# A change to a kernel

A Trainium2 kernel in Tile for eight cores. Each change is traced through the code before it is run; then its result is given, and at the end why.

## The inputs

From the reference program:

~~~python
D_MODEL = 2048
BATCH = 1
SEQ = 256
DEPTH = 2
HEAD_DIM = 128
ROT_DIM = HEAD_DIM // 4
ROPE_THETA = 500000.0
NORM_EPS = 1e-6
D_FF = 4 * D_MODEL
D_PLE = 256
N_A_LAYERS = DEPTH // 2
N_B_LAYERS = DEPTH - N_A_LAYERS
QBLOCK = 128
NEG_INF = -1e30
FORCE_SCORE = 1e9
TINY = 1e-20
DILATED_GROUPS = ((128, 1), (512, 4), (2048, 16))
HEADS_PER_GROUP_A = D_MODEL // (2 * HEAD_DIM)
NSA_HEADS = D_MODEL // HEAD_DIM
NSA_KV_GROUPS = 4
CMP_LEN = 32
CMP_STRIDE = 16
CMP_HIDDEN = 2 * HEAD_DIM
SLC_LEN = 64
SLC_TOP_N = 16
WIN_LEN = 512
N_NSA_BRANCH = 3
kernel_name = "yoco_dilated_nsa_hybrid"
_drawn_inputs = setup_float32
def setup_float32(seed: int = 0) -> dict:
    key = jax.random.key(0)
    ks = jax.random.split(key, 24)
    f32 = jnp.float32
    def nrm(k, shape, fan_in, scale=1.0):
        return jax.random.normal(k, shape, f32) * (scale * fan_in ** -0.5)
    def gain(k, shape):
        return 1.0 + 0.02 * jax.random.normal(k, shape, f32)
    GA = len(DILATED_GROUPS)
    a_in_cols = 3 * GA * HEADS_PER_GROUP_A * HEAD_DIM
    a_out_rows = HEADS_PER_GROUP_A * HEAD_DIM
    b_q_cols = NSA_HEADS * HEAD_DIM + N_NSA_BRANCH * NSA_HEADS
    kv_cols = 6 * NSA_KV_GROUPS * HEAD_DIM
    return {
        "x": jax.random.normal(ks[0], (BATCH, SEQ, D_MODEL), f32),
        "p": jax.random.normal(ks[1], (DEPTH, BATCH, SEQ, D_PLE), f32),
        "a_w_in": nrm(ks[2], (N_A_LAYERS, D_MODEL, a_in_cols), D_MODEL),
        "a_w_out": nrm(ks[3], (N_A_LAYERS, a_out_rows, D_MODEL), a_out_rows),
        "b_w_qg": nrm(ks[4], (N_B_LAYERS, D_MODEL, b_q_cols), D_MODEL),
        "b_w_out": nrm(ks[5], (N_B_LAYERS, NSA_HEADS * HEAD_DIM, D_MODEL), NSA_HEADS * HEAD_DIM),
        "kv_norm_g": gain(ks[6], (D_MODEL,)),
        "w_kv_shared": nrm(ks[7], (D_MODEL, kv_cols), D_MODEL),
        "cmp_pe_k": 0.1 * jax.random.normal(ks[8], (CMP_LEN, HEAD_DIM), f32),
        "cmp_w1_k": nrm(ks[9], (CMP_LEN * HEAD_DIM, CMP_HIDDEN), CMP_LEN * HEAD_DIM),
        "cmp_w2_k": nrm(ks[10], (CMP_HIDDEN, HEAD_DIM), CMP_HIDDEN, 2.0),
        "cmp_pe_v": 0.1 * jax.random.normal(ks[11], (CMP_LEN, HEAD_DIM), f32),
        "cmp_w1_v": nrm(ks[12], (CMP_LEN * HEAD_DIM, CMP_HIDDEN), CMP_LEN * HEAD_DIM),
        "cmp_w2_v": nrm(ks[13], (CMP_HIDDEN, HEAD_DIM), CMP_HIDDEN, 2.0),
        "attn_norm_g": gain(ks[14], (DEPTH, D_MODEL)),
        "mlp_norm_g": gain(ks[15], (DEPTH, D_MODEL)),
        "mlp_w1": nrm(ks[16], (DEPTH, D_MODEL, D_FF), D_MODEL),
        "mlp_w2": nrm(ks[17], (DEPTH, D_FF, D_MODEL), D_FF, 0.5),
        "ple_norm_g": gain(ks[18], (DEPTH, D_MODEL)),
        "ple_w_gate": nrm(ks[19], (DEPTH, D_MODEL, D_MODEL), D_MODEL),
        "ple_w_proj": nrm(ks[20], (DEPTH, D_PLE, D_MODEL), D_PLE, 0.5),
        "final_norm_g": gain(ks[21], (D_MODEL,)),
    }
def setup_float32(seed=0):
    import zlib
    import numpy as np
    out = dict(_drawn_inputs(seed))
    spreads = {}
    factors = {'kv_norm_g': 6.148,
     'cmp_pe_k': 4.098,
     'attn_norm_g': 6.448,
     'mlp_norm_g': 3.634,
     'ple_norm_g': 64.0,
     'final_norm_g': 7.596,
     'cmp_pe_v': 8.0}
    for name, (base, spread) in spreads.items():
        noise = np.random.default_rng([zlib.crc32(name.encode()), seed]).standard_normal(out[name].shape)
        drawn = base * np.exp(spread * noise) if base else spread * noise
        out[name] = __import__('jax').numpy.asarray(drawn.astype(out[name].dtype))
    for name, factor in factors.items():
        out[name] = (out[name] * factor).astype(out[name].dtype)
    return out
def setup_inputs():
    return {k: jnp.asarray(v).astype(jnp.bfloat16) for k, v in setup_float32(0).items()}
~~~

## The kernel

This version passes the check below. Parts that the changes do not touch are left out, as marked.

~~~python
import ml_dtypes
import numpy as np
import concourse.bass as bass
from concourse import mybir
C8 = ("core_a", "core_b", "hbm")
F32 = mybir.dt.float32
BF = mybir.dt.bfloat16
F16 = mybir.dt.float16
ACTF = mybir.ActivationFunctionType
OP = mybir.AluOpType
AX = mybir.AxisListType
ET = mybir.EngineType
NEG = -1e30
EPS = 1e-6
TINY = 1e-20
QS = 128.0 ** -0.5
GELU_C = float(np.sqrt(2.0 / np.pi))
def input_shard_spec():
    col = (None, None, C8)
    return {
        "a_w_out": col,
        "mlp_w1": col,
# ... lines 23 to 35 left out
def _rope_tab(pos):
    inv = (np.float32(500000.0) ** (-np.arange(16, dtype=np.float32) * np.float32(2.0 / 32))).astype(np.float32)
    ang = (pos.astype(np.float32)[:, None] * inv[None, :]).astype(np.float32)
    c, s = np.cos(ang), np.sin(ang)
    return np.concatenate([c, c], 1).astype(np.float32), np.concatenate([-s, s], 1).astype(np.float32)
# ... lines 41 to 54 left out
    def m(t, s, g):
        ok = t >= s
        if g == 0:
            ok = ok & (t - s <= 128)
        elif g == 1:
            ok = ok & ((t - s) % 4 == 0)
        elif g == 2:
            ok = ok & ((t - s) % 16 == 0)
        return np.where(ok, 0.0, NEG)
# ... lines 64 to 98 left out
LOOK = 0.3
OFF_TRI = 768
OFF_OK = 896
OFF_CMP = (898, 914)
A, B = 0, 1
EST = {
# ... lines 105 to 229 left out
    'A53': (1.06, 0.00),
    'B41': (0.37, 1.44),
    'A54': (1.17, 0.00),
    'B42': (0.00, 0.36),
    'A55': (1.36, 0.00),
    'B43': (0.12, 0.43),
    'A56': (1.06, 2.99),
    'B44': (0.53, 2.50),
    'A57': (1.06, 0.00),
    'B45': (1.49, 1.89),
    'A58': (1.06, 0.00),
    'A59': (1.06, 0.00),
    'A60': (1.06, 0.00),
    'B46': (1.16, 0.00),
    'B47': (1.06, 2.23),
    'A61': (1.06, 0.00),
    'A62': (1.06, 0.00),
    'A63': (1.06, 0.00),
    'A64': (1.06, 1.78),
    'B48': (1.06, 0.00),
    'B49': (0.24, 0.00),
    'B50': (1.16, 0.00),
    'B51': (1.06, 0.00),
    'A65': (0.53, 0.50),
    'B52': (1.06, 0.00),
    'A66': (0.53, 0.65),
    'B53': (1.06, 0.00),
    'A67': (0.61, 2.96),
    'B54': (1.06, 0.00),
    'B55': (1.36, 0.00),
    'A68': (1.19, 0.00),
    'A69': (1.06, 4.50),
    'B56': (1.17, 0.79),
    'B57': (1.06, 0.00),
    'B58': (1.06, 0.00),
    'B59': (1.06, 0.00),
    'A70': (0.00, 0.00),
    'A71': (0.00, 0.00),
    'B60': (1.06, 0.00),
    'B61': (1.06, 0.00),
    'B62': (1.06, 0.00),
    'B63': (1.06, 0.00),
    'B64': (1.06, 0.00),
    'B65': (0.53, 2.09),
    'B66': (0.53, 0.98),
    'B67': (0.61, 0.33),
    'B68': (1.14, 0.00),
    'B69': (1.06, 4.50),
    'B70': (0.00, 0.00),
    'B71': (0.00, 0.00),
}
class K:
    def __init__(self, tc, ins, outs, pool, psum):
        self.tc, self.nc, self.ins, self.outs = tc, tc.nc, ins, outs
        self.pool, self.psum = pool, psum
        self.loads = []
        self.n = 0
        self.stage = "head"
        self.tag = "H"
        self.done = {}
        self.fresh = []
        self.wps = None
    def nm(self, s):
        self.n += 1
        return f"{s}_{self.stage}x{self.tag}_{self.n}"
    def ps(self, shape, dt=F32):
        return self.psum.tile(shape, dt, tag="ps", name=self.nm("ps"), bufs=5)
    def ps2(self, shape, dt=F32):
        return self.psum.tile(shape, dt, tag="ps2", name=self.nm("ps2"), bufs=1)
    def sb(self, shape, dt, tag, bufs=1):
        return self.pool.tile(shape, dt, tag=tag, name=self.nm(tag), bufs=bufs)
    def const(self, shape, dt, name):
        return self.pool.tile(shape, dt, tag=name, name=name, bufs=1)
    def ld(self, out, in_, depth=None):
        d = self.nc.sync.dma_start(out=out, in_=in_)
        if depth is not None and len(self.loads) >= depth:
            self.tc.add_manual_dep(
                d.ins, self.loads[-depth].ins.name,
                mybir.DependencyInfo(mybir.DependencyClass.Sync, mybir.DependencyReason.DATA),
                reason="bound the loads in flight")
        self.loads.append(d)
        return d
    def bcast(self, out, in_, pat, a2a=False):
        cc = self.cc
        sem = cc.sems[self.semi]
        self.semi += 1
        kw = {"rearrange": pat} if a2a else {"repeat": pat}
        inc = cc.remote_dma_broadcast_einops(out, in_, remote_sem=sem, **kw)
        return lambda: cc.wait_inc(sem, inc, acquire=[out])
    def warm(self, gap, w=None):
        n = int((0.75 * gap - 0.2) / 0.3)
        w = self.ident if w is None else w
        if n < 1:
            return
        if self.wps is None:
            self.wps = self.psum.tile([128, 4, 128], F32, tag="warm", name="warm_0", bufs=1)
        for _ in range(n):
            self.nc.tensor.matmul(self.wps[:], w, w.unsqueeze(1).to_broadcast([128, 4, 128]), start=True, stop=True)
    def event(self, name, extra=0.0):
        self.fresh.append((name, extra))
def _interleave(k, actors):
    t = 0.0
    live = [dict(name=n, ready=r, rank=p, gen=g, need=(), cls=0, i=0) for n, r, p, g in actors]
    while live:
        cand = []
        for a in live:
            if all(e in k.done for e in a["need"]):
                cand.append((max([t, a["ready"]] + [k.done[e] for e in a["need"]]), a))
        first = min(c[0] for c in cand)
        start, a = min(((s, a) for s, a in cand if s <= first + 0.15), key=lambda c: (c[1]["cls"], c[1]["rank"]))
        end = start + EST.get(f"{a['name']}{a['i']}", (0.0, 0.0))[0]
        for s2, a2 in cand:
            if a2["cls"] < a["cls"] or (a2["cls"] == a["cls"] and a2["rank"] < a["rank"]):
                if s2 < end and s2 - start <= LOOK * (end - s2):
                    start, a = s2, a2
                    end = start + EST.get(f"{a['name']}{a['i']}", (0.0, 0.0))[0]
        k.warm(start - t)
        k.tag = f"{a['name']}{a['i']}"
        a["i"] += 1
        _i0 = k.nc.next_id()
        try:
            r = next(a["gen"])
        except StopIteration:
            live.remove(a)
            r = (0.0, 0.0)
        dur, lat = EST.get(k.tag, r[:2])
        print('LOG',k.tag,k.stage,round(start,2),dur,lat,_i0,k.nc.next_id())
        t = start + dur
        a["ready"] = t + lat
        a["need"] = r[2] if len(r) > 2 else ()
        a["cls"] = r[3] if len(r) > 3 else 0
        for name, extra in k.fresh:
            k.done[name] = t + extra
        k.fresh.clear()
def kernel(tc, ins, outs):
    with (
        tc.sbuf_pool(name="sb", bufs=1) as pool,
        tc.psum_pool(name="ps", bufs=1) as psum,
        tc.manual_schedule(engines={ET.PE, ET.Activation, ET.DVE, ET.SP}),
    ):
        _build(K(tc, ins, outs, pool, psum))
def _build(k):
    tc, nc, ins, outs = k.tc, k.nc, k.ins, k.outs
    mm, tr, act, dve, pl = nc.tensor.matmul, nc.tensor.transpose, nc.scalar, nc.vector, nc.gpsimd
    pid = nc.sync.partition_id()
    pidv = nc.vector.partition_id()
    cf_np, cr_np, cm_np, id_np, pcf_np, pch_np = _tables()
    cf_d, cr_d, cm_d, id_d = (nc.inline_tensor(t, n) for t, n in ((cf_np, "tab_cf"), (cr_np, "tab_cr"), (cm_np, "tab_cm"), (id_np, "tab_id")))
    pcf_d, pch_d = nc.inline_tensor(pcf_np, "tab_pcf"), nc.inline_tensor(pch_np, "tab_pch")
    RB = [[k.const([128, 2080], F16, f"rb{X}{i}") for i in range(3)] for X in range(2)]
    kvrecv = [k.const([128, 24, 128], F16, f"kvr{X}") for X in range(2)]
    strecv = [[k.const([8, 128], F32, f"st{X}{i}") for i in range(2)] for X in range(2)]
    cmprecv = [k.const([128, 8, 32], F32, f"cmpr{X}") for X in range(2)]
    shared = [t[:] for row in RB for t in row] + [t[:] for t in kvrecv + cmprecv] + [t[:] for row in strecv for t in row]
    ident_t = k.const([128, 128], BF, "ident")
    ident = k.ident = ident_t[:]
    gin = k.const([56, 128], BF, "gin")
    x = ins["x"][0]
    xb = [RB[1][1][:, 0:2048].bitcast(BF), RB[1][2][:, 0:2048].bitcast(BF)]
    k.ld(xb[0][:, 0:1024], x[0:128, 0:1024])
    k.ld(ident, id_d[:, :])
    k.ld(gin[0:16, :], ins["attn_norm_g"][0].rearrange("(k p) -> k p", p=128))
    k.ld(xb[0][:, 1024:2048], x[0:128, 1024:2048])
    k.ld(xb[1], x[128:256, :])
    cold = k.const([128, 128], BF, "cold")
    dve.memset(cold[:], 1.0)
    k.warm(3.5, cold[:])
    a_in = ins["a_w_in"][0].rearrange("(k p) c -> p k c", p=128)
    w_in = k.sb([128, 16, 1024], BF, "slotA")
    w_in8 = k.sb([128, 16, 128], BF, "slotD")
    cf = k.const([128, 128], F32, "cf")
    cr = k.const([8, 128], F32, "cr")
    cm = k.const([128, 930], BF, "cm")
    xo = k.sb([128, 2, 256], BF, "htok", 2)
    for kk in range(16):
        k.ld(w_in[:, kk, :], a_in[:, kk, bass.ds(pid * 1024, 1024)])
    k.ld(cf[:], cf_d[:, :])
    k.ld(cm[:], cm_d[:, :])
    for q in range(4):
        k.ld(w_in8[:, 4 * q:4 * q + 4, :], a_in[:, 4 * q:4 * q + 4, bass.ds(pid * 128 + 8192, 128)], 4)
    k.ld(xo[:], x[:, bass.ds(pid * 256, 256)].rearrange("(t p) c -> p t c", p=128), 4)
# ... lines 411 to 414 left out
    DEP = 3
# ... lines 416 to 425 left out
    dve.memset(nhalf[:], -0.5)
    def rstd_col(ss, tag):
        ms = k.sb([128, 1], F32, tag + "ms", 2)
        dve.tensor_scalar(ms[:], ss, 1.0 / 2048, EPS, OP.mult, OP.add)
        r = k.sb([128, 1], F32, tag, 2)
        pl.tensor_tensor(r[:], ms[:], nhalf[:], OP.pow)
        return r
# ... lines 433 to 436 left out
    def gcol(i, c):
        return gT[:, 48 + 2 * i + c:49 + 2 * i + c]
    def bc(ap, shape):
        return ap.to_broadcast(shape)
    xgTh = [k.sb([128, 8, 256], F16, f"part{i}") for i in range(2)]
    for X in range(2):
        for hf in range(2):
# ... lines 444 to 450 left out
            else:
                for j in range(8):
                    act.mul(xgTh[1][:, j, X * 128:(X + 1) * 128], pt[:, j, :], gT[:, 8 + j:9 + j])
    rq = []
    for X in range(2):
        ss = k.sb([128, 1], F32, "ss0", 2)
        junk = k.sb([128, 2048], BF, "slotG")
        act.activation(junk[:], xb[X], ACTF.Square, accum_out=ss[:])
        r = rstd_col(ss[:], f"rq{X}")
        rq.append((r,))
    acc = [[k.ps([128, 4, 128]) for s in range(2)] for X in range(2)]
    def xgl(kk, X):
        return xgTh[kk // 8][:, kk % 8, X * 128:(X + 1) * 128]
    def qkv_mm(kk, X):
        for s in range(2):
            mm(acc[X][s][:], xgl(kk, X), w_in[:, kk, 512 * s:512 * s + 512], start=(kk == 0), stop=(kk == 15))
# ... lines 467 to 476 left out
    W = {}
    def load_w1(L, halves=(0, 1)):
        if 0 in halves:
            W["w1", L] = k.sb([128, 16, 1024], BF, "slotB")
        w1 = W["w1", L]
        s1 = ins["mlp_w1"][L].rearrange("(k p) c -> p k c", p=128)
        for c in halves:
            for q in range(8):
                if L == 0:
                    k.ld(w1[:, 2 * q:2 * q + 2, c * 512:c * 512 + 512], s1[:, 2 * q:2 * q + 2, c * 512:c * 512 + 512], 4)
                else:
                    k.ld(w1[:, 2 * q + c, :], s1[:, 2 * q + c, :], 3)
    def load_w2(L):
        w2 = k.sb([128, 8, 2048], BF, "slotA")
        s2 = ins["mlp_w2"][L].rearrange("(k p) c -> p k c", p=128)
        for q, z in [(i % 8, i // 8) for i in range(16)]:
                k.ld(w2[:, q, z * 1024:(z + 1) * 1024], s2[:, q, z * 1024:(z + 1) * 1024], 4 if L == 0 else 3)
                if L == 0 and q == 7 and z == 0:
                    load_p()
        W["w2", L] = w2
    def load_256(src, key, slot="slotG"):
        w = k.sb([128, 16, 256], BF, slot)
        s = src.rearrange("(k p) c -> p k c", p=128)
        for q in range(4):
            k.ld(w[:, 4 * q:4 * q + 4, :], s[:, 4 * q:4 * q + 4, :], 3)
        W[key] = w
    def load_p():
        t = k.sb([128, 8, 256], BF, "part1")
        W["p"], W["wp"] = [], []
        for L in range(2):
            pi, wp = t[:, 4 * L:4 * L + 2, :], t[:, 4 * L + 2:4 * L + 4, :]
            k.ld(pi, ins["p"][L, 0].rearrange("(t p) c -> p t c", p=128), DEP)
            k.ld(wp, ins["ple_w_proj"][L].rearrange("(k p) c -> p k c", p=128), DEP)
            W["p"].append(pi)
            W["wp"].append(wp)
# ... lines 512 to 539 left out
    def when_both(key, fn):
        cnt[key] = cnt.get(key, 0) + 1
        if cnt[key] == 2:
            fn()
    load_w1(0)
    def rbk(kk):
        o = (kk % 2) * 1024 + (kk // 2) * 128
        return slice(o, o + 128)
    KORD = [2 * r for r in range(8)] + [2 * r + 1 for r in range(8)]
    with tc.collective(replica_groups=[list(range(8))], shared_outs=shared, sems=64) as cc:
        k.cc, k.semi = cc, 0
        H = [dict() for _ in range(2)]
# ... lines 552 to 563 left out
        def vpass():
            for kk in range(16):
                k.stage = "V"
                for X in range(2):
                    mm(vacc[X][:], xgl(kk, X), w_in8[:, kk, :], start=(kk == 0), stop=(kk == 15))
                if kk % 4 == 3:
                    yield (0.53, 0.3)
            for X in range(2):
                act.mul(vtok[X][:, 2, :], vacc[X][:], rq[X][0][:])
            load_w2(0)
            k.event("V", 0.6)
        def fillers():
            yield (0.0, 0.0, ("V", "o0A"))
            k.stage = "fill"
            pt = k.ps([128, 56], BF)
            tr(pt[:], gin[:, :], ident[0:56, 0:56])
            act.copy(gT[:, 16:56], pt[:, 16:56])
            for X in range(2):
                k.stage = "fill"
                pt = k.ps([128, 2, 128], BF)
                for c in range(2):
                    tr(pt[:, c, :], xo[:, X, c * 128:(c + 1) * 128], ident)
                dve.tensor_copy(hT[X][:], pt[:])
                for c in range(2):
                    next_g(X, c, 0)
                k.event("hT" + "AB"[X])
                yield (0.2, 0, ("p_ok",) if X else ("o0B",))
            for L in range(2):
                k.stage = "fill"
                pt = k.ps([128, 2, 256], BF)
                for t in range(2):
                    for c in range(2):
                        tr(pt[:, c, t * 128:(t + 1) * 128], W["p"][L][:, t, c * 128:(c + 1) * 128], ident)
                pTs = k.sb([128, 2, 256], BF, "htok", 2)
                dve.tensor_copy(pTs[:], pt[:])
                yield (0.3, 0.6)
                k.stage = "fill"
                pp = k.ps([128, 2, 256])
                for c in range(2):
                    for j in range(2):
                        mm(pp[:, c, :], pTs[:, j, c * 128:(c + 1) * 128], W["wp"][L][:, j, :], start=(j == 0), stop=(j == 1))
                act.mul(pptok[L][:], pp[:], 0.5)
                yield (0.5, 0.6)
            k.event("pp")
            yield (0.0, 0.0, ("l1loads",))
            for key, g0 in (("kv", 16), ("q", 32)):
                w = W[key]
                W[key + "g"] = w[:].bitcast(F16)
                for kk in range(16):
                    if key == "kv" or kk % 2:
                        dve.tensor_scalar(W[key + "g"][:, kk, :], w[:, kk, :], gT[:, g0 + kk:g0 + kk + 1], None, OP.mult)
                    else:
                        act.mul(W[key + "g"][:, kk, :], w[:, kk, :], gT[:, g0 + kk:g0 + kk + 1])
                    if kk == 15:
                        k.event("w" + key, 0.6)
                    if kk % 2:
                        yield (0.0, 0.5)
            yield (0.0, 0.0, ("mlp2_0",))
            k.stage = "fill"
            pt = k.ps([128, 8], BF)
            tr(pt[:], W["pe_in"][:], ident[0:8, 0:8])
            act.copy(peT[:], pt[:])
            k.event("peT")
        def rope(src, dst, cos, sin, shape, tag):
            ta = k.sb(shape, F32, tag + "a")
            tb = k.sb(shape, F32, tag + "b")
            dve.tensor_tensor(tb[:, :, 0:16], src[:, :, 16:32], sin[:, :, 0:16], OP.mult)
            dve.tensor_tensor(tb[:, :, 16:32], src[:, :, 0:16], sin[:, :, 16:32], OP.mult)
            dve.tensor_tensor(ta[:], src[:, :, 0:32], cos, OP.mult)
            dve.tensor_tensor(dst[:, :, 0:32], ta[:], tb[:], OP.add)
        def next_g(X, c, gi):
            act.mul(hTg[X][:, c, :], hT[X][:, c, :], gcol(gi, c))
        def add_send(X, c, ps, gi, dst, key, dt=F16):
            hg = k.sb([128, 128], dt, "hg", 6)
            if gi is None:
                dve.tensor_tensor(hg[:], ps, hT[X][:, c, :], OP.add)
            else:
                dve.scalar_tensor_tensor(hg[:], ps, gcol(gi, c), hTg[X][:, c, :], OP.mult, OP.add)
            H[X][key, c] = k.bcast(dst[:, c * 1024:(c + 1) * 1024].rearrange("p (r f) -> p r f", r=8),
                                   hg[:], "R p f -> S p R f")
            dve.tensor_tensor(hT[X][:, c, :], ps, hT[X][:, c, :], OP.add)
        def sq_c(X, c):
            sq = k.sb([128, 128], BF, f"sq{X}", 2)
            act.activation(sq[:], hT[X][:, c, :], ACTF.Square)
            H[X]["sq", c] = sq
        def stat_send(X, i):
            pst = k.ps([1, 128])
            for c in range(2):
                mm(pst[:], ones_bf[:], H[X]["sq", c][:], start=(c == 0), stop=(c == 1))
            st = k.sb([1, 128], F32, "strow", 2)
            act.copy(st[:], pst[:])
            H[X]["wait_st"] = k.bcast(strecv[X][i % 2][:], st[:], "R p f -> S (R p) f")
        def stat_inv(X, i):
            H[X]["wait_st"]()
            pst = k.ps([128, 128])
            mm(pst[:], ones8[:], strecv[X][i % 2][:], start=True, stop=True)
            r = k.sb([128, 128], F32, f"rbc{X}")
            dve.tensor_scalar(r[:], pst[:], 1.0 / 2048, EPS, OP.mult, OP.add)
            dve.reciprocal(r[:], r[:])
            H[X]["rbc"] = r
        def stat_col(X, i):
            H[X]["wait_st"]()
            pst = k.ps([128, 1])
            mm(pst[:], strecv[X][i % 2][:], ones8[:, 0:1], start=True, stop=True)
            H[X]["rc"] = rstd_col(pst[:], f"rc{X}")
        b16 = lambda t: t[:, 0:2048].bitcast(BF)
        f16 = lambda t: t[:, 0:2048]
        def outproj(X, w, nk, gi, dst, key):
            rb = RB[X][0]
            st = k.stage
            for c in range(2):
                k.stage = st
                po = k.ps([128, 128])
                for n, r in enumerate(range(8) if nk == 8 else KORD):
                    if c == 0 and n in (0, 8):
                        H[X]["o", n // 8]()
                    sl = slice(r * 128, r * 128 + 128) if nk == 8 else rbk(r)
                    mm(po[:], w[:, r, c * 128:(c + 1) * 128], rb[:, sl], start=(n == 0), stop=(n == nk - 1))
                add_send(X, c, po[:], gi, dst, key)
                sq_c(X, c)
                if c == 0 and nk == 16:
                    yield (1.06, 0.0)
            for c in range(2):
                next_g(X, c, gi + 1)
        def mlp(X, L, st_i):
            rb, dst = RB[X][1], f16(RB[X][2])
            w1 = W["w1", L]
            u = k.sb([128, 8, 128], BF, f"u{X}")
            pz = None
            for f in range(8):
                k.stage = f"m1{'AB'[X]}{L}"
                if f % 2 == 0:
                    pz = k.ps([128, 2, 128])
                for n, kk in enumerate(KORD):
                    if f == 0 and n in (0, 8):
                        H[X]["h", n // 8]()
                    mm(pz[:, f % 2, :], w1[:, kk, f * 128:(f + 1) * 128], rb[:, rbk(kk)], start=(n == 0), stop=(n == 15))
                if f % 2 == 1:
                    rl = k.sb([128, 2, 128], F16, f"rl{X}", 2)
                    act.activation(rl[:], pz[:], ACTF.Relu)
                    dve.tensor_tensor(u[:, f - 1:f + 1, :], rl[:], rl[:], OP.mult)
                if f == 0:
                    yield (1.06, 0.0, (), 1)
                    k.stage = f"st{'AB'[X]}{L}"
                    stat_send(X, st_i)
                if f == 6:
                    stat_inv(X, st_i)
                if f == 7:
                    when_both(("m1", L), lambda: load_w1(1, (0,)) if L == 0 else None)
                    k.event(f"mlp1_{L}")
                yield (1.06, 0.0 if f < 7 else 0.3, ("pp",) if f == 7 and X else (), 1)
            w2 = W["w2", L]
            part = k.sb([128, 2, 8, 128], F16, f"part{X}")
            py = None
            for j in range(16):
                k.stage = f"m2{'AB'[X]}{L}"
                c, sdst = j // 4 % 2, j // 8 * 4 + j % 4
                if j % 2 == 0:
                    py = k.ps([128, 2, 128])
                co = (2 * sdst + c) * 128
                for f in range(8):
                    mm(py[:, j % 2, :], w2[:, f, co:co + 128], u[:, f, :], start=(f == 0), stop=(f == 7))
                if j % 2 == 1:
                    dve.tensor_tensor(part[:, c, sdst - 1:sdst + 1, :], py[:],
                                      bc(H[X]["rbc"][:].unsqueeze(1), [128, 2, 128]), OP.mult)
                    if sdst == 7:
                        H[X]["a2a", c] = k.bcast(dst[:, c * 1024:(c + 1) * 1024].rearrange("p (r f) -> p r f", r=8),
                                                 part[:, c], "R p S f -> S p R f", a2a=True)
                    if j == 3 and X == 0 and L == 0:
                        k.event("p_ok")
                    if j == 15:
                        k.event(f"mlp2_{L}")
                    yield (1.06, 0.0 if j < 15 else 3.4, (), 1 if j < 15 else 0)
        def mlpsum(X, gi):
            rb = RB[X][2]
            st = k.stage
            for c in range(2):
                k.stage = st
                py = k.ps([128, 128])
                H[X]["a2a", c]()
                for r in range(8):
                    o = c * 1024 + r * 128
                    mm(py[:], id16[:], rb[:, o:o + 128], start=(r == 0), stop=(r == 7))
                add_send(X, c, py[:], gi, b16(RB[X][0]), "h", BF)
                sq_c(X, c)
                if c == 0:
                    yield (0.53, 0.5)
        def chain(X):
            nx = "AB"[X]
            yield (0.0, 0.0, ("r0A",) if X else ())
            k.stage = "a0" + nx
            snd = kvrecv[X][:].rearrange("p a b -> p (a b)")[:, 0:2048].bitcast(F32).rearrange("p (s f) -> p s f", s=8)
            act.mul(snd[:, 0:4, :], acc[X][0][:], rq[X][0][:])
            dve.tensor_scalar(snd[:, 4:8, :], acc[X][1][:], rq[X][0][:], None, OP.mult)
            rcv = RB[X][2][:, 0:2048].bitcast(F32).rearrange("p (s f) -> p s f", s=8)
            H[X]["qkv"] = k.bcast(rcv, snd, "R p S f -> S p R f", a2a=True)
            yield (0.0, 3.0 if X else 0.0, ("k0A",) if X else ())
            k.stage = "a0" + nx
            k.event("r0" + nx)
            H[X]["qkv"]()
            cs_ = bc(cf[:, X * 64:X * 64 + 32].unsqueeze(1), [128, 6, 32])
            sn_ = bc(cf[:, X * 64 + 32:X * 64 + 64].unsqueeze(1), [128, 6, 32])
            qk = rcv
            rope(qk[:, 0:6, :], qk[:, 0:6, :], cs_, sn_, [128, 6, 32], "rp")
            act.copy(vtok[X][:, 0:2, :], rcv[:, 6:8, :])
            yield (0.0, 1.4, ("sc0A",) if X else ())
            k.stage = "a0" + nx
            qT = k.sb([128, 3, 128], F32, "qT", 2)
            pq, pk = k.ps([128, 3, 128]), k.ps([128, 3, 128])
            for g in range(3):
                tr(pq[:, g, :], qk[:, g, :], id32)
            act.mul(qT[:], pq[:], QS)
            for g in range(3):
                tr(pk[:, g, :], qk[:, 3 + g, :], id32)
            dve.tensor_copy(kT[:, :, X * 128:(X + 1) * 128], pk[:])
            k.event("k0" + nx)
            yield (0.8, 0.6, ("hTA",) if X else ())
            k.stage = "a0" + nx
            nk = 128 * (X + 1)
            k.event("sc0" + nx)
            sc = k.ps2([128, 3, nk])
            for g in range(3):
                fst = g == 0 or (X == 1 and g == 2)
                if X == 1:
                    mm(sc[:, g, 0:128], ident, cm[:, 384 + g * 128:512 + g * 128], start=fst, stop=False)
                mm(sc[:, g, nk - 128:nk], ident, cm[:, g * 128:g * 128 + 128], start=fst and X == 0, stop=False)
            for g in range(3):
                mm(sc[:, g, :], qT[:, g, :], kT[:, g, 0:nk], start=False, stop=g == 2 or (X == 1 and g == 1))
            nm = k.sb([128, 1], F32, "nm0", 2)
            dve.tensor_reduce(nm[:], sc[:], AX.XY, OP.max, negate=True)
            den = k.sb([128, 1], F32, "den0", 2)
            P = k.sb([128, 4 * nk], F16, "P" + nx)
            act.activation(P[:, 0:3 * nk], sc[:].rearrange("p a b -> p (a b)"), ACTF.Exp, bias=nm[:], accum_out=den[:])
            yield (1.0 * (X + 1), 1.2 + 0.6 * X)
            k.stage = "a0" + nx
            rec = k.sb([128, 1], F32, "rec0", 2)
            dve.reciprocal(rec[:], den[:])
            dve.tensor_scalar(P[:, 0:3 * nk], P[:, 0:3 * nk], rec[:], None, OP.mult)
            yield (0.0, 0.5)
            k.stage = "a0" + nx
            nb = 3 * (X + 1)
            PT = k.sb([128, 4 * (X + 1), 128], F16, f"u{X}")
# ... lines 806 to 817 left out
            act.copy(o[:], po[:])
            H[X]["o", 0] = k.bcast(RB[X][0][:, 0:1024].rearrange("p (r f) -> p r f", r=8), o[:], "R p f -> S p R f")
            k.event("o0" + nx)
            yield (0.066 * nb, 3.4, ("hT" + nx,))
            k.stage = "op" + nx
            yield from outproj(X, w_o0, 8, 0, f16(RB[X][1]), "h")
            def after_o0():
                load_256(ins["ple_w_gate"][0], ("gate", 0))
                load_l1()
                k.event("l1loads", 25.0)
            when_both("o0", after_o0)
            yield (1.06, 3.0, (), 1)
# ... lines 830 to 840 left out
            for c in range(2):
                k.stage = "g0" + nx
                pg = k.ps([128, 128])
                for n, kk in enumerate(KORD):
                    if c == 0 and n in (0, 8):
                        H[X]["h", n // 8]()
                    mm(pg[:], rb[:, rbk(kk)], wg[:, kk, c * 128:(c + 1) * 128], start=(n == 0), stop=(n == 15))
                    if c == 0 and n == 11:
                        stat_col(X, 1)
                        rh = k.sb([128, 1], F32, "rh", 2)
                        dve.tensor_scalar(rh[:], H[X]["rc"][:], 0.5, None, OP.mult)
                t = k.sb([128, 128], F32, "zg", 2)
                act.activation(t[:], pg[:], ACTF.Tanh, scale=rh[:])
                dve.scalar_tensor_tensor(gup[:, c, :], t[:], 1.0, pptok[0][:, X, c * 128:c * 128 + 128], OP.add, OP.mult)
                yield (1.06, 0.0 if c == 0 else 0.7)
            for c in range(2):
# ... lines 857 to 863 left out
            def after_g0():
                load_256(ins["b_w_out"][0], "o1")
                load_w1(1, (1,))
                load_w2(1)
# ... lines 868 to 888 left out
            dve.tensor_scalar(kvr[:], pk[:, :, 0:32], rc[:], None, OP.mult)
            act.mul(kv16[:, :, 32:128], pk[:, :, 32:128], rc[:])
            rope(kvr, kv16, pcf[:, X, 0], pcf[:, X, 1], [128, 3, 32], "rp")
            H[X]["kv"] = k.bcast(kvrecv[X][:].rearrange("p (r b) c -> p r (b c)", r=8),
                                 kv16[:].rearrange("p b c -> p (b c)"), "R p f -> S p R f")
            k.event("kv_t" + nx, 5.2)
            yield (1.7, 0.0, ("wq",))
            k.stage = "q" + nx
# ... lines 897 to 908 left out
            dve.tensor_scalar(qr[:], pqv[:, :, 0:32], rcs[:, 0:1], None, OP.mult)
            act.mul(q16[:, :, 32:128], pqv[:, :, 32:128], rcs[:, 0:1])
            gt = k.sb([128, 48], F32, "gt", 2)
            act.activation(gt[:], pq[:, 256:304], ACTF.Tanh, scale=rcs[:, 1:2])
            cos = bc(cf[:, X * 64:X * 64 + 32].unsqueeze(1), [128, 2, 32])
            sin = bc(cf[:, X * 64 + 32:X * 64 + 64].unsqueeze(1), [128, 2, 32])
            rope(qr, q16, cos, sin, [128, 2, 32], "rq")
            gs = k.sb([128, 3, 2], F32, "gs" + nx)
            dve.tensor_scalar(gs[:], gt[:].rearrange("p (b h) -> p b h", b=3)[:, :, bass.ds(pidv * 2, 2)], 0.5, 0.5, OP.mult, OP.add)
            yield (1.3, 1.3)
            k.stage = "q" + nx
# ... lines 920 to 936 left out
            for v in range(2):
                pe_b = peT[:, 4 * v:4 * v + 4].unsqueeze(1).unsqueeze(3).to_broadcast([128, 4, 4, 8])
                dve.tensor_tensor(z[:, v], pz[:, 4 * v:4 * v + 4, :].rearrange("p g (l i) -> p g l i", l=4), pe_b, OP.add)
            ks_ = k.sb([128, 4, 128], F16, "qk", 2)
            src = kvrecv[X][:].rearrange("p (j g) c -> p j g c", g=4)
# ... lines 942 to 953 left out
            act.copy(cs[:, :, 1].rearrange("p g m i -> p m g i"), ph[:])
            H[X]["cmp"] = k.bcast(cmprecv[X][:], cs[:].rearrange("p g d m i -> p (g d) (m i)"), "R p S f -> S p R f", a2a=True)
            pt = k.ps([128, 2, 128], F16)
            for b in range(2):
                tr(pt[:, b, :], ks_[:, 2 * b, :], id16[:])
            act.copy(kT1[:, :, X * 128:(X + 1) * 128], pt[:])
            k.event("k1" + nx)
            yield (0.7, 0.4, ("k1A", "k1" + nx))
            k.stage = "s1" + nx
# ... lines 963 to 971 left out
            P = k.sb([128, 4, nk], F16, "P" + nx)
            gsv = gs[:, 1:3, :].rearrange("p b h -> p h b")
            for h in range(2):
                hs_ = slice(2 * h, 2 * h + 2)
                dve.tensor_reduce(nm[:, hs_], sc[:, hs_, :], AX.X, OP.max, negate=True)
                for i in (2 * h, 2 * h + 1):
                    act.activation(P[:, i, :], sc[:, i, :], ACTF.Exp, bias=nm[:, i:i + 1], accum_out=den[:, i:i + 1])
            H[X]["cmp"]()
            hs = k.sb([128, 32], F32, "hs", 2)
            dve.tensor_reduce(hs[:], cmprecv[X][:].rearrange("p r f -> p f r"), AX.X, OP.add)
            t1 = k.sb([128, 32], F32, "gl", 2)
            dve.tensor_tensor(t1[:], hs[:], hs[:], OP.mult)
            dve.tensor_scalar(t1[:], t1[:], 0.044715, 1.0, OP.mult, OP.add)
            dve.tensor_tensor(t1[:], t1[:], hs[:], OP.mult)
            act.activation(t1[:], t1[:], ACTF.Tanh, scale=GELU_C)
            ge = k.sb([128, 2, 2, 8], F16, "ge", 2)
            dve.scalar_tensor_tensor(ge[:].rearrange("p v h i -> p (v h i)"), t1[:], 1.0, hs[:], OP.add, OP.mult)
            yield (0.53 * (X + 1), 2.0 + 0.6 * X)
            k.stage = "c2" + nx
# ... lines 991 to 993 left out
                    mm(pc[:, v, :], ge[:, v, hh, :], W["wc2"][:, v, hh, :], start=(hh == 0), stop=(hh == 1))
            kcr = k.sb([8, 1, 32], F32, "kcr", 2)
            kc16 = k.sb([8, 1, 128], F16, "kc16", 2)
            dve.tensor_scalar(kcr[:, 0, :], pc[:, 0, 0:32], 0.5, None, OP.mult)
            act.mul(kc16[:, 0, 32:128], pc[:, 0, 32:128], 0.5)
            act.mul(vc[X][:], pc[:, 1, :], 0.5)
            cos = cr[:, X * 64:X * 64 + 32].unsqueeze(1)
            sin = cr[:, X * 64 + 32:X * 64 + 64].unsqueeze(1)
            rope(kcr, kc16, cos, sin, [8, 1, 32], "rc8")
            for h in range(2):
                hs_ = slice(2 * h, 2 * h + 2)
                dve.reciprocal(fac[:, hs_], den[:, hs_])
                dve.tensor_tensor(fac[:, hs_], fac[:, hs_], gsv[:, h, :], OP.mult)
                for i in (2 * h, 2 * h + 1):
                    dve.tensor_scalar(P[:, i, :], P[:, i, :], fac[:, i:i + 1], None, OP.mult)
            yield (0.2, 0.9)
            k.stage = "c2" + nx
            pt = k.ps([128, 8], F16)
            tr(pt[:], kc16[:, 0, :], id16[0:8, 0:8])
            act.copy(kcT[:, 8 * X:8 * X + 8], pt[:])
            k.event("kc" + nx)
            yield (0.03, 0.4, ("kcA", "kc" + nx))
            k.stage = "c2" + nx
            nb = X + 1
            n = 8 * nb
            sc = k.ps([128, 2, n])
            for h in range(2):
                mm(sc[:, h, :], ident, cm[:, OFF_CMP[X]:OFF_CMP[X] + n], start=True, stop=False)
                mm(sc[:, h, :], qT[:, h, :], kcT[:, 0:n], start=False, stop=True)
            nm = k.sb([128, 2], F32, "nmc", 2)
            dve.tensor_reduce(nm[:], sc[:], AX.X, OP.max, negate=True)
            den = k.sb([128, 2], F32, "denc", 2)
            Pc = k.sb([128, 2, 16], F16, "Pc", 2)
            for h in range(2):
                act.activation(Pc[:, h, 0:n], sc[:, h, :], ACTF.Exp, bias=nm[:, h:h + 1], accum_out=den[:, h:h + 1])
            fac = k.sb([128, 2], F32, "facc", 2)
            dve.tensor_scalar(fac[:], den[:], TINY, None, OP.max)
            dve.reciprocal(fac[:], fac[:])
            dve.tensor_tensor(fac[:], fac[:], gs[:, 0, :], OP.mult)
            if X == 0:
                dve.tensor_tensor(fac[:], fac[:], bc(cm[:, OFF_OK:OFF_OK + 1], [128, 2]), OP.mult)
            for h in range(2):
                dve.tensor_scalar(Pc[:, h, 0:n], Pc[:, h, 0:n], fac[:, h:h + 1], None, OP.mult)
            yield (0.1, 0.3)
            k.stage = "s1" + nx
            PT = k.sb([128, 4 * nb, 128], F16, f"u{X}")
            for q in range(2):
                pp = k.ps([128, 2 * nb, 128], F16)
                for i in (2 * q, 2 * q + 1):
                    for t in range(nb):
                        tr(pp[:, (i - 2 * q) * nb + t, :], P[:, i, t * 128:(t + 1) * 128], id16[:])
                (act.copy if q == 0 else dve.tensor_copy)(PT[:, 2 * q * nb:2 * (q + 1) * nb, :], pp[:])
            yield (0.27 * nb, 0.8)
            k.stage = "c2" + nx
            pp = k.ps([8, 2, 2, 128], F16)
            for h in range(2):
                for r in range(nb):
                    tr(pp[:, h, r, :], Pc[:, h, 8 * r:8 * r + 8], id16[:])
            PTc = k.sb([8, 2, 2, 128], F16, "PTc")
            act.copy(PTc[:, :, 0:nb, :], pp[:, :, 0:nb, :])
            dsto = RB[X][0][:, 0:2048]
            for h in range(2):
                po = k.ps([128, 128])
                todo = [(ksel[t][:, 1 + 2 * b, :], PT[:, (2 * h + b) * nb + t, :]) for b in range(2) for t in range(nb)]
                todo += [(vc[r][:], PTc[:, h, r, :]) for r in range(nb)]
                for i, (l, r_) in enumerate(todo):
                    mm(po[:], l, r_, start=(i == 0), stop=(i == len(todo) - 1))
                o = k.sb([128, 128], F16, "o1", 2)
                if h == 0:
                    act.copy(o[:], po[:])
                else:
                    dve.tensor_copy(o[:], po[:])
                H[X]["o", h] = k.bcast(dsto[:, h * 1024:(h + 1) * 1024].rearrange("p (r f) -> p r f", r=8),
                                       o[:], "R p f -> S p R f")
            k.event("att1" + nx)
            yield (1.2, 3.3)
            k.stage = "op" + nx
            yield from outproj(X, W["o1"], 16, 2, f16(RB[X][1]), "h")
            yield (1.06, 3.0, (), 1)
            yield from mlp(X, 1, 3)
            k.stage = "ms" + nx
            yield from mlpsum(X, 3)
            yield (0.53, 0.8)
            k.stage = "ms" + nx
            stat_send(X, 4)
            pt = k.ps([128, 2, 128])
            for c in range(2):
                tr(pt[:, c, :], hT[X][:, c, :], id32)
            ht = k.sb([128, 256], F32, "htok", 2)
            act.copy(ht[:], pt[:].rearrange("p a b -> p (a b)"))
            yield (0.6, 1.7)
            wg = W["gate", 1]
            rb = b16(RB[X][0])
            fin = k.sb([128, 2, 130], F16, "fin", 2)
            dve.memset(fin[:, :, 129:130], 0.0)
            finr = RB[X][1][:, 0:2080]
            for c in range(2):
                k.stage = "g1" + nx
                pg = k.ps([128, 128])
                for n, kk in enumerate(KORD):
                    if c == 0 and n in (0, 8):
                        H[X]["h", n // 8]()
                    mm(pg[:], rb[:, rbk(kk)], wg[:, kk, c * 128:(c + 1) * 128], start=(n == 0), stop=(n == 15))
                    if c == 0 and n == 11:
                        stat_col(X, 4)
                        rh = k.sb([128, 1], F32, "rh", 2)
                        dve.tensor_scalar(rh[:], H[X]["rc"][:], 0.5, None, OP.mult)
                cs_ = slice(c * 128, c * 128 + 128)
                t = k.sb([128, 128], F32, "zg", 2)
                act.activation(t[:], pg[:], ACTF.Tanh, scale=rh[:])
                dve.scalar_tensor_tensor(t[:], t[:], 1.0, pptok[1][:, X, cs_], OP.add, OP.mult)
                dve.tensor_tensor(ht[:, cs_], ht[:, cs_], t[:], OP.add)
                junk = k.sb([128, 128], F32, "zg", 2)
                ssf = k.sb([128, 1], F32, "ssf", 2)
                act.activation(junk[:], ht[:, cs_], ACTF.Square, accum_out=ssf[:])
                dve.tensor_tensor(fin[:, c, 0:128], ht[:, cs_], W["gf"][:, cs_], OP.mult)
                dve.tensor_copy(fin[:, c, 128:129].bitcast(BF), ssf[:])
                H[X]["fin", c] = k.bcast(finr[:, c * 1040:(c + 1) * 1040].rearrange("p (r f) -> p r f", r=8),
                                         fin[:, c, :], "R p f -> S p R f")
                yield (1.06, 0.0 if c == 0 else 4.5)
            k.stage = "fin" + nx
            for c in range(2):
                H[X]["fin", c]()
            fr = finr.rearrange("p (c r f) -> p c r f", c=2, r=8)
            ss = k.sb([128, 1], F32, "ssr", 2)
            dve.tensor_reduce(ss[:], finr.rearrange("p (q f) -> p q f", q=16)[:, :, 128:129].bitcast(BF), AX.XY, OP.add)
            r = rstd_col(ss[:], f"rc{X}")
            ob = k.sb([128, 8, 2, 128], BF, f"part{X}")
            for q in range(2):
                sl = slice(4 * q, 4 * q + 4)
                for c in range(2):
                    if q == 0 and c == 0:
                        act.mul(ob[:, 4:8, 1, :], fr[:, 1, 4:8, 0:128], r[:])
                    if q == 0 or c == 0:
                        dve.tensor_scalar(ob[:, sl, c, :], fr[:, c, sl, 0:128], r[:], None, OP.mult)
                (nc.sync if q == 0 else nc.scalar).dma_start(
                    out=outs[0][0, X * 128:(X + 1) * 128, q * 1024:(q + 1) * 1024],
                    in_=ob[:, sl].rearrange("p r c f -> p (r c f)"))
            yield (0.0, 0.0)
        _interleave(k, [("A", 0.0, 0, chain(A)), ("B", 0.3, 1, chain(B)), ("V", 1.5, 2, vpass()), ("F", 9.0, 3, fillers())])
~~~

## The check

Each version is built for the chip and then run in the instruction-level simulator with its race detector on. The run must end, and the outputs must be finite and agree with the reference within bounds. A version can fail by a data race, a semaphore race, a deadlock, NaN or inf, wrong values, a read of memory that it has not written, or a refusal by the build. The simulator fills memory that was never written with NaN and refuses most reads of bytes that still belong to an earlier tile. Tile gives a tile its slot at its first write; tiles of one tag take their slots in the order in which the code first writes them, while other ready work may be reordered; a deadlock over slots is found when the kernel is built. The race detector takes semaphore waits and drains, with what follows from them, as order. Queue order serves between TensorE's matmuls and transposes, except in the row-tile case below; on another engine it does not order a compute instruction's write after an earlier compute instruction's read, whatever the distance. It also counts as data races, when nothing orders them, two engines on one PSUM bank and 32-partition quadrant, reads included; two matmuls from different row tiles of one tiling mode into one bank and quadrant; and two Pool instructions in which different Q7 cores both read or both write the same 16 partitions, the cores being counted from each operand's start partition. A wait on an engine's compute instruction covers its earlier compute instructions. Most reads of SBUF or PSUM bytes last written under another tensor's name are refused, padding included.

## Change 1, to the kernel above

~~~diff
--- before.py
+++ after.py
@@ -317,7 +317,7 @@
         inc = cc.remote_dma_broadcast_einops(out, in_, remote_sem=sem, **kw)
         return lambda: cc.wait_inc(sem, inc, acquire=[out])
     def warm(self, gap, w=None):
-        n = int((0.75 * gap - 0.2) / 0.3)
+        n = int((0.65 * gap - 0.2) / 0.3)
         w = self.ident if w is None else w
         if n < 1:
             return
@@ -711,6 +711,7 @@
                 if f == 7:
                     when_both(("m1", L), lambda: load_w1(1, (0,)) if L == 0 else None)
                     k.event(f"mlp1_{L}")
+                    k.event(f"m1done{L}{'AB'[X]}")
                 yield (1.06, 0.0 if f < 7 else 0.3, ("pp",) if f == 7 and X else (), 1)
             w2 = W["w2", L]
             part = k.sb([128, 2, 8, 128], F16, f"part{X}")
@@ -1081,11 +1082,10 @@
                 tr(pt[:, c, :], hT[X][:, c, :], id32)
             ht = k.sb([128, 256], F32, "htok", 2)
             act.copy(ht[:], pt[:].rearrange("p a b -> p (a b)"))
-            yield (0.6, 1.7)
+            yield (0.6, 1.7, () if X else ("m1done1B",))
             wg = W["gate", 1]
             rb = b16(RB[X][0])
             fin = k.sb([128, 2, 130], F16, "fin", 2)
-            dve.memset(fin[:, :, 129:130], 0.0)
             finr = RB[X][1][:, 0:2080]
             for c in range(2):
                 k.stage = "g1" + nx
@@ -1104,10 +1104,8 @@
                 dve.scalar_tensor_tensor(t[:], t[:], 1.0, pptok[1][:, X, cs_], OP.add, OP.mult)
                 dve.tensor_tensor(ht[:, cs_], ht[:, cs_], t[:], OP.add)
                 junk = k.sb([128, 128], F32, "zg", 2)
-                ssf = k.sb([128, 1], F32, "ssf", 2)
-                act.activation(junk[:], ht[:, cs_], ACTF.Square, accum_out=ssf[:])
+                act.activation(junk[:], ht[:, cs_], ACTF.Square, accum_out=fin[:, c, 128:130].bitcast(F32))
                 dve.tensor_tensor(fin[:, c, 0:128], ht[:, cs_], W["gf"][:, cs_], OP.mult)
-                dve.tensor_copy(fin[:, c, 128:129].bitcast(BF), ssf[:])
                 H[X]["fin", c] = k.bcast(finr[:, c * 1040:(c + 1) * 1040].rearrange("p (r f) -> p r f", r=8),
                                          fin[:, c, :], "R p f -> S p R f")
                 yield (1.06, 0.0 if c == 0 else 4.5)
@@ -1116,18 +1114,19 @@
                 H[X]["fin", c]()
             fr = finr.rearrange("p (c r f) -> p c r f", c=2, r=8)
             ss = k.sb([128, 1], F32, "ssr", 2)
-            dve.tensor_reduce(ss[:], finr.rearrange("p (q f) -> p q f", q=16)[:, :, 128:129].bitcast(BF), AX.XY, OP.add)
+            dve.tensor_reduce(ss[:], finr.rearrange("p (q f) -> p q f", q=16)[:, :, 128:130].bitcast(F32), AX.XY, OP.add)
             r = rstd_col(ss[:], f"rc{X}")
             ob = k.sb([128, 8, 2, 128], BF, f"part{X}")
-            for q in range(2):
-                sl = slice(4 * q, 4 * q + 4)
-                for c in range(2):
-                    if q == 0 and c == 0:
-                        act.mul(ob[:, 4:8, 1, :], fr[:, 1, 4:8, 0:128], r[:])
-                    if q == 0 or c == 0:
-                        dve.tensor_scalar(ob[:, sl, c, :], fr[:, c, sl, 0:128], r[:], None, OP.mult)
-                (nc.sync if q == 0 else nc.scalar).dma_start(
-                    out=outs[0][0, X * 128:(X + 1) * 128, q * 1024:(q + 1) * 1024],
-                    in_=ob[:, sl].rearrange("p r c f -> p (r c f)"))
+            for q in range(4):
+                sl = slice(2 * q, 2 * q + 2)
+                dve.tensor_scalar(ob[:, sl, 0, :], fr[:, 0, sl, 0:128], r[:], None, OP.mult)
+                if q == 3:
+                    dve.tensor_scalar(ob[:, sl, 1, :], fr[:, 1, sl, 0:128], r[:], None, OP.mult)
+                else:
+                    act.mul(ob[:, sl, 1, :], fr[:, 1, sl, 0:128], r[:])
+                if q % 2:
+                    (nc.sync if q == 1 else nc.scalar).dma_start(
+                        out=outs[0][0, X * 128:(X + 1) * 128, (q // 2) * 1024:(q // 2 + 1) * 1024],
+                        in_=ob[:, 2 * q - 2:2 * q + 2].rearrange("p r c f -> p (r c f)"))
             yield (0.0, 0.0)
         _interleave(k, [("A", 0.0, 0, chain(A)), ("B", 0.3, 1, chain(B)), ("V", 1.5, 2, vpass()), ("F", 9.0, 3, fillers())])
~~~

### Trace

1. Hunks, in the diff's order.
 - `warm`: the factor goes from 0.75 to 0.65, so fewer matmuls go into the PSUM tile `wps` (tag `warm`).
 - `mlp`: an event `m1done{L}{'AB'[X]}` is added at f == 7.
 - `chain`, before the last gate: A's yield now needs `m1done1B`, and the memset of `fin[:, :, 129:130]` goes.
 - Gate loop: `ssf` and the `tensor_copy` into column 128 go. The Square's `accum_out` is now `fin[:, c, 128:130].bitcast(F32)`.
 - Final: the reduce reads `128:130` as F32. The scaling of `ob` (tag `part{X}`) is split into four q trips on DVE and ACT, with two output DMAs.

2. `warm`. The first call has gap 3.5: before, int(2.425/0.3) = 8; now int(2.075/0.3) = 6. `wps` is still created there, with weights `cold`, which `dve.memset(cold[:], 1.0)` wrote. Each matmul has `start=True, stop=True`, and no printed line reads `wps`. Small gaps return at `if n < 1`. Fewer trips remove writes only, and nothing waits on them. Closed.

3. Event name. For L = 1 and X = 1 the f-string gives `m1done1B`, which is the string that A needs. `_interleave` moves `k.fresh` into `k.done` after B's step.
 Can B be blocked on A at that point? B's late needs are `k1A`, `kcA` and `pp`. A raised the first two in its layer-1 attention, long before its own gate, and the filler raises `pp`. B therefore stays a candidate until f = 7, and `min` over `cand` is not empty on this account. No emission deadlock follows.

4. Slots under the new emission order. A's `ht` (tag `htok`, 2 slots) is written by `act.copy` before the yield, so A holds one slot while it waits. B's mlp uses `uB`, `rlB`, `ps`, `strow` and `rbcB`, and takes no `htok`. A's `ps` tile `pt` is released by that same copy. `fin` has two slots and two tiles, one per chain. `zg` tiles are consumed within their step. No slot cycle appears in the printed lines.

5. Remote buffer reuse. `finr` is `RB[X][1][:, 0:2080]`, last read by the layer-1 `mlp` of the same X. A's `fin` send comes after it has waited for `H["h"]` from every core, and those cores sent it after that mlp. Emitting A's gate later only widens the distance. The bcast count is unchanged, so the `semi` numbers stay within 64 as before. Closed by `H[X]["h", n // 8]()`.

6. Bytes of `fin`. Shape [128, 2, 130] in F16, 260 bytes per c. Column 128 starts at byte 256 for c = 0 and 516 for c = 1; both are multiples of 4, so the fp32 accumulator is element-aligned, as the Trainium skill's SBUF page requires. Columns 128 and 129 together are the 4 bytes of one fp32. The accumulator writes both, so the removed memset leaves no unwritten byte. DVE writes 0:128 and ACT writes 128:130, disjoint, and the bcast reads `fin[:, c, :]` after both. An unwritten read is closed.

7. Reader. `finr` viewed as q = 16 blocks of 130 F16: block q's statistic starts at byte 260q + 256, a multiple of 4. The F32 view is [128, 16, 1] with step 65. Both `H[X]["fin", c]()` waits precede it and acquire 1040 elements each, 8 blocks, 2080 in all. Summing 16 partials of 128 squares covers 2048 columns. `rstd_col` then divides by 2048. The value is more precise than the bf16 one.

8. What dtype travels? Question: is the broadcast data still finite as the DMA sees it? `fin` is F16, and the source is `fin[:, c, :]`, not bitcast; `finr` is F16 too. Column 129 (the high half, little-endian) holds the fp32's sign, exponent and top mantissa bits. For sums around 1 to 1e5 it is roughly 0x3F80 to 0x47C3, whose F16 exponent field is not all ones. Column 128 holds the low 16 mantissa bits, which are effectively arbitrary. An F16 whose bits 14 to 10 are all ones is inf or NaN, one pattern in 32. Per core there are 128 partitions × 2 c × 2 X = 512 such words, so about 16 of them are NaN or inf as F16.

9. Contrast with the removed lines. `fin[:, c, 128:129].bitcast(BF)` put a bf16 there: the high half of an fp32, which for these sums is a finite F16 pattern, and 129 was set to 0.0. The old message was thus finite in its declared dtype throughout. Elsewhere, fp32 data in an F16 buffer is sent through an F32 view on both sides: `snd` and `rcv` are both `.bitcast(F32)`. The new send is the one printed place where a transfer's declared dtype does not match part of its bits. On the chip an uncast copy preserves bytes; the Trainium skill does not say how a simulator judges the values. The check does count NaN or inf.

10. Final loop. Trips q = 0, 1, 2, 3 give sl 0:2, 2:4, 4:6, 6:8. DVE writes c = 0 on all; ACT writes c = 1 for q 0 to 2 and DVE for q = 3. All 16 blocks are covered. At q = 1 the DMA takes `ob[:, 0:4]` to columns 0:1024; at q = 3 `ob[:, 4:8]` to 1024:2048. Each DMA follows its writers, and the writers hit disjoint bytes. `ob` is 4096 bytes, like `part`, so the slot is unchanged. `fr[..., 0:128]` leaves the statistic columns out. Closed.

11. Weighing. Ordering, slots, coverage, alignment and arithmetic all close. The riskiest new access is the F16 broadcast of raw fp32 halves: its values include F16 NaN and inf patterns nearly certainly, though the reader reinterprets them properly and the outputs themselves would be right. If values are judged in the transfer's dtype, it fails there, at chain A's first `fin` send; if the move is judged as bytes, it passes. The care that the earlier lines took to keep each F16 word finite tilts the forecast to non-finite values on the way.

Verdict before the run: it produces NaN or inf (chance of passing: 43 in 100).

### Result

The version produced NaN or inf.

~~~text
concourse.bass_interp.WorkerFailure: Worker process crashed during simulation: 1 (exit code 1), 2 (exit code 1), 3 (exit code 1), 4 (exit code 1), 5 (exit code 1), 6 (exit code 1), 7 (exit code 1), 8 (exit code 1)
Worker 1 raised bass_rust.NonfiniteError: fin_m1B1xA68_342_2988 has 4 nan elements, 0.02403846153846154%
(The other workers' errors are in this exception's `raised`, and on stderr.)
~~~

## Trying a fix

Step 8 found this: the `fin` send declares F16 over raw fp32 halves. The named source view `fin[:, c, :]` has 128 × 130 = 16640 elements; 4 NaN are the printed 0.024038%, and 128/32 = 4 were expected. Steps 2 to 7 and 10 hold.

~~~diff
--- before.py
+++ after.py
@@ -1107,6 +1107,6 @@
                 act.activation(junk[:], ht[:, cs_], ACTF.Square, accum_out=fin[:, c, 128:130].bitcast(F32))
                 dve.tensor_tensor(fin[:, c, 0:128], ht[:, cs_], W["gf"][:, cs_], OP.mult)
-                H[X]["fin", c] = k.bcast(finr[:, c * 1040:(c + 1) * 1040].rearrange("p (r f) -> p r f", r=8),
-                                         fin[:, c, :], "R p f -> S p R f")
+                H[X]["fin", c] = k.bcast(finr[:, c * 1040:(c + 1) * 1040].bitcast(F32).rearrange("p (r f) -> p r f", r=8),
+                                         fin[:, c, :].bitcast(F32), "R p f -> S p R f")
                 yield (1.06, 0.0 if c == 0 else 4.5)
             k.stage = "fin" + nx
~~~

Both sides become F32 views of 65 words per block, over the same 260 bytes. The statistic is then a finite fp32. A pair of finite F16 values cannot have an all-ones fp32 exponent, because the high half would need an all-ones F16 exponent. Bytes, offsets, slots and counts stay. What remains is a bitcast refused on these slices, or a later fault hidden so far; both look unlikely. Chance of passing: 90 in 100.

The patched version passed the check.

The run confirms that F32 ends pass the check. The hunk moves the same bytes, so it only quieted the check; the patched version was not run on a chip. It gives up nothing of the change. "Steps 2 to 7 and 10 hold" is too wide: step 4's `uB`, `rlB` and `rbcB` are `u1`, `rl1` and `rbc1`. "The named source view" overstates: the message names the tile, and the view follows from its percentage.

## Why change 1 failed

The rule follows from the message and the patched run together: the simulator judges the source of a broadcast like this one in the dtype of the view through which it is read, and NaN there raises `NonfiniteError`. Before the change, a bf16 high half and the 0.0 of the memset kept both statistic columns finite as F16.

On a chip the transfer would be a plain copy: the Trainium skill's DMA page ties a cast to differing dtypes, and both ends were F16, so only the checker objects (not run).

The trace in hindsight. The forecast was right, by the right cause; steps 8 and 9 decided it. Step 4 misnames B's tags: X is the integer 1, so `f"u{X}"` gives `u1`, and likewise `rl1` and `rbc1`; its conclusion does not change. The result settles the doubt left in steps 8 and 11: values are judged in the dtype of the view through which the source is read for the broadcast, since the message names `fin`, the source, and the patched version, which recasts the broadcast's two ends alone, passed. Step 11's "first `fin` send" was a guess. The A68 in the tile's name puts it in chain A, but `fin` is named where it is made, before the loop over c, so the name does not tell c = 0 from c = 1; c = 0 is likely, since its send comes first and about 4 of its 128 low halves were expected to be NaN or inf.

To carry over. When a change packs an fp32 value into a buffer of a 16-bit float dtype, check the dtype under which every later access, transfers included, reads those bytes, and work out whether either half can be a NaN or inf pattern there.
